# A change to a kernel

A Trainium2 kernel in raw Bass. Each change is traced through the code before it is run; then its result is given, and at the end why.

## The inputs

From the reference program:

~~~python
D_MODEL = 2048
BATCH = 1
SEQ = 256
DEPTH = 2
CHUNK = 64
Q_BLOCK = 128
N_EVEN = (DEPTH + 1) // 2
N_ODD = DEPTH // 2
FOX_HEADS = 8
FOX_HEAD_DIM = 128
FOX_WIDTH = FOX_HEADS * FOX_HEAD_DIM
LRU_WIDTH = 1024
LRU_BLOCKS = 8
LRU_CONV = 4
LRU_C = 8.0
SWA_Q_HEADS = 16
SWA_KV_HEADS = 2
SWA_HEAD_DIM = 64
SWA_WINDOW = 128
MLA_HEADS = 8
MLA_Q_RANK = 512
MLA_KV_RANK = 256
MLA_NOPE = 128
MLA_ROPE = 64
MLA_V = 128
ROPE_THETA = 10000.0
FFN_HIDDEN = -(-8 * D_MODEL // (3 * 256)) * 256
EVEN_IN = 3 * FOX_WIDTH + FOX_HEADS + 2 * LRU_WIDTH
EVEN_MIX = FOX_WIDTH + LRU_WIDTH
ODD_IN = SWA_Q_HEADS * SWA_HEAD_DIM + 2 * SWA_KV_HEADS * SWA_HEAD_DIM + MLA_Q_RANK + MLA_KV_RANK + MLA_ROPE
ODD_MIX = SWA_Q_HEADS * SWA_HEAD_DIM + MLA_HEADS * MLA_V
DEEPNORM_ALPHA = (2 * DEPTH) ** 0.25
DEEPNORM_BETA = (8 * DEPTH) ** -0.25
LN_EPS = 1e-5
RMS_EPS = 1e-6
kernel_name = 'hybrid_fox_rglru_swasink_mla_trunk'
~~~

The reference program's inputs, by name, type and shape:

~~~text
x: float32 [1, 256, 2048]
positions: int32 [1, 256]
ev_w_in: float32 [1, 2048, 5128]
ev_forget_bias: float32 [1, 8]
ev_conv_w: float32 [1, 4, 1024]
ev_conv_b: float32 [1, 1024]
ev_rgate_w: float32 [1, 8, 128, 128]
ev_rgate_b: float32 [1, 1024]
ev_igate_w: float32 [1, 8, 128, 128]
ev_igate_b: float32 [1, 1024]
ev_lru_lambda: float32 [1, 1024]
ev_w_out: float32 [1, 2048, 2048]
od_w_in: float32 [1, 2048, 2112]
od_sinks: float32 [1, 16]
od_q_norm: float32 [1, 512]
od_w_qb: float32 [1, 512, 1536]
od_kv_norm: float32 [1, 256]
od_w_kvb: float32 [1, 256, 2048]
od_w_out: float32 [1, 2048, 2048]
ln_mix_g: float32 [2, 2048]
ln_mix_b: float32 [2, 2048]
ffn_w_gate: float32 [2, 2048, 5632]
ffn_w_up: float32 [2, 2048, 5632]
ffn_w_down: float32 [2, 5632, 2048]
ln_ffn_g: float32 [2, 2048]
ln_ffn_b: float32 [2, 2048]
~~~

## The kernel

This version passes the check below. Parts that the changes do not touch are left out, as marked.

~~~python
from contextlib import ExitStack
import math
import concourse.bass as bass
from concourse import mybir
ALU = mybir.AluOpType
ACT = mybir.ActivationFunctionType
AX = mybir.AxisListType
F32 = mybir.dt.float32
F32R = mybir.dt.float32r
I32 = mybir.dt.int32
P = 128
T = 256
TT = T // P
D = 2048
KD = D // P
COLS = 512
UK = 2
SLOTS = 4
UNIT = UK * COLS
UPB = KD // UK
FOX_HEADS, FOX_W = 8, 1024
LRU_W, LRU_B, CONV = 1024, 8, 4
LRU_C = 8.0
SWA_Q, SWA_KV, SWA_DH = 16, 2, 64
MLA_H, QR_RANK, KV_RANK, NOPE, ROPE, MLA_V = 8, 512, 256, 128, 64, 128
THETA = 10000.0
FFN = 5632
KF = FFN // P
ALPHA = 4.0 ** 0.25
LN_EPS, RMS_EPS = 1e-5, 1e-6
NEG = -1.0e30
FFN_BLOCKS = FFN // COLS
DOWN_UNITS = KF // UK
STREAM = [
# ... lines 35 to 40 left out
SPAN = []
# ... lines 42 to 50 left out
UNITS = _u
TR_STEPS = [("x", 8), ("ln0", 8), ("gu0", 2 * FFN_BLOCKS), ("ln1", 8), ("rms", 3), ("kswa", 1), ("rope", 3),
            ("ln2", 8), ("gu1", 2 * FFN_BLOCKS)]
TR0, HI0 = {}, {}
_n = _h = 0
for _name, _c in TR_STEPS:
    TR0[_name], HI0[_name] = _n, _h
    _n += _c
    _h += 0 if _name in ("kswa", "rope") else _c
E_OUT_K = [8, 10, 0, 2, 4, 6, 12, 14]
O_OUT_HEAD = [(b, k) for ks in ((8, 10, 12, 14), (0, 2), (4, 6)) for b in range(2) for k in ks]
FOX = [("fox", j, t) for j in range(4) for t in range(2)]
ODD = [("mla", j, t) for j in range(4) for t in range(2)] + [("swa", j, t) for j in range(8) for t in range(2)]
FOX_STEPS, ODD_STEPS = len(FOX) + 3, len(ODD) + 3
FOX_AFTER = [j for j in range(16) if j % 4][:FOX_STEPS]
AHEAD_OF_CHUNK = [(), (0,), (1, 2), (3, 4, 5, 6, 7)]
# ... lines 67 to 71 left out
):
    ctx = ExitStack()
    with ctx:
        base = (nc.sbuf_base + 63) // 64 * 64
        top = [base]
        def place(name, shape, dt, at=None):
            size = 4
            for s in shape[1:]:
                size *= s
            off = top[0] if at is None else at
            if at is None:
                top[0] = off + (size + 31) // 32 * 32
            return nc.alloc_sbuf_tensor_at(name, shape, dt, offset=off)
        xTh = place("xTh", [P, KD, T], F32R)
        xTl = place("xTl", [P, KD, T], F32R)
        xres = place("xres", [P, TT, D], F32)
        raw = place("raw", [P, SLOTS, UNIT], F32)
        whi = place("whi", [P, SLOTS, UNIT], F32R)
# ... lines 90 to 96 left out
        gb = place("gb", [P, 2, D], F32)
        sg = place("sg", [P, TT, COLS], F32, g0)
        hbuf = place("hbuf", [P, TT, COLS], F32, g0 + 4 * TT * COLS)
        nlf = place("nlf", [P, TT, FOX_HEADS, P], F32, g0)
        rgd = place("rgd", [P, LRU_B, T], F32, g0 + 4 * TT * FOX_HEADS * P)
# ... lines 102 to 111 left out
        mx = place("mx", [P, 2, 2], F32)
        lsum = place("lsum", [P, 2, 2], F32)
        rl = place("rl", [P, 2, 2], F32)
        es = place("es", [P, 2, 2], F32)
        mix0 = top[0]
        qT = place("qT", [P, 8, T], F32)
        kT = place("kT", [P, 8, T], F32)
        vt = place("vt", [P, TT, FOX_W], F32)
        uT0 = top[0]
        uT = place("uT", [P, LRU_B, T + CONV - 1], F32)
        gT = place("gT", [P, LRU_B, T], F32)
        uc0 = top[0]
        uc = place("uc", [P, LRU_B, T], F32)
        rt = place("rt", [P, LRU_B, T], F32)
        it0 = top[0]
        it = place("it", [P, LRU_B, T], F32)
        rw0 = top[0]
        rw = place("rw", [P, LRU_B, P], F32)
        iw = place("iw", [P, LRU_B, P], F32)
        eTh = [place("eTh0", [P, 8, T], F32R, uc0), place("eTh1", [P, 8, T], F32R, uT0)]
        eTl = [place("eTl0", [P, 8, T], F32R, it0), place("eTl1", [P, 8, T], F32R, rw0)]
        cmask = place("cmask", [P, T], F32)
        tri = place("tri", [P, T], F32)
        wf = place("wf", [P, KD, FOX_HEADS], F32)
        wfh = place("wfh", [P, KD, P], F32R, g0)
        wfl = place("wfl", [P, KD, P], F32R, g0 + 4 * KD * P)
        fT = place("fT", [P, T], F32, uT0 + 4 * LRU_B * (T + CONV - 1))
        fb = place("fb", [P, FOX_HEADS], F32)
        cw = place("cw", [P, CONV, LRU_B], F32)
        cols = place("cols", [P, 4, LRU_B], F32)
        clam = place("clam", [P, 2, LRU_B], F32)
        lz = place("lz", [P, 6, LRU_B], F32)
        fz = place("fz", [P, 7, TT * FOX_HEADS], F32)
        cq = place("cq", [P, TT, FOX_HEADS], F32)
        assert top[0] <= nc.sbuf_usable_end, (top[0], nc.sbuf_usable_end)
        top[0] = mix0 + 4 * 8 * T
        qnT = place("qnT", [P, 8, T], F32)
        knT = place("knT", [P, 8, T], F32)
        qr0 = top[0]
        qr = place("qr", [P, TT, 10, ROPE], F32)
        qro = place("qro", [P, TT, 10, ROPE], F32)
        rtmp = place("rtmp", [P, 10, ROPE // 2], F32)
        cT0 = top[0]
        cTh = place("cTh", [P, 6, T], F32R)
        cTl = place("cTl", [P, 6, T], F32R)
        cqs = place("cqs", [P, TT, QR_RANK], F32)
        ckvs = place("ckvs", [P, TT, KV_RANK], F32)
        mTh = place("mTh", [P, 8, T], F32R, cT0)
        mTl = place("mTl", [P, 8, T], F32R, cT0 + 4 * 8 * T)
        sTh = place("sTh", [P, 4, T], F32R, qr0)
        sTl = place("sTl", [P, 4, T], F32R, qr0 + 4 * 4 * T)
        assert 2 * 4 * 4 * T <= cT0 - qr0 and 2 * 4 * 8 * T <= top[0] - cT0
        qrT = place("qrT", [P, 4, T], F32)
        krz = place("krz", [P, 2, T], F32)
        kvs = place("kvs", [P, TT, 2 * P], F32)
        kz = place("kz", [P, SWA_KV, 2, T], F32)
        vd = place("vd", [P, TT, SWA_KV, P], F32)
        vm = place("vm", [P, TT, MLA_H, MLA_V], F32)
        bmask = place("bmask", [P, 2, T], F32, m0)
        wmask = place("wmask", [P, 2, T], F32, m0 + 4 * 2 * T)
        bmr = place("bmr", [P, 2, T], F32R)
        wmr = place("wmr", [P, 2, T], F32R)
        pos_i = place("pos_i", [P, TT], I32)
        pos = place("pos", [P, TT], F32)
        invf = place("invf", [P, ROPE // 2], F32)
        trig = place("trig", [P, 6, TT, ROPE // 2], F32)
        sinks = place("sinks", [P, SWA_Q], F32)
        qkg = place("qkg", [P, 6], F32)
        rms = place("rms", [P, 4, 2 * TT], F32)
        assert top[0] <= nc.sbuf_usable_end, (top[0], nc.sbuf_usable_end)
        def bank(name):
            return ctx.enter_context(nc.psum_tensor(name, [P, COLS], F32))
        acc = [[bank(f"acc{p}{t}") for t in range(2)] for p in range(2)]
        misc = [bank(f"misc{n}") for n in range(4)]
        scb, trb = misc[0:2], misc[2:4]
        def sem(name):
            return ctx.enter_context(nc.semaphore(name))
        w_in = [sem(f"w_in{s}") for s in range(SLOTS)]
        w_hi = sem("w_hi")
        w_lo = sem("w_lo")
        w_used = sem("w_used")
        acc_free = [sem(f"acc_free{p}") for p in range(2)]
        tr_ready = sem("tr_ready")
        tr_hi = sem("tr_hi")
        tr_free = sem("tr_free")
        x_in = [sem(f"x_in{c}") for c in range(4)]
        y_ready = sem("y_ready")
        tile0_done = sem("tile0_done")
        res0_done = sem("res0_done")
        up0_done = sem("up0_done")
        h0_ready = sem("h0_ready")
        stats_done = [sem(f"stats_done{t}") for t in range(TT)]
        ln_var = sem("ln_var")
        ln_sd = sem("ln_sd")
        gb_in = sem("gb_in")
        out_done = sem("out_done")
        dv = sem("dv")
        av = sem("av")
        pv = sem("pv")
        consts = sem("consts")
        ev_in = sem("ev_in")
        od_in = sem("od_in")
        wf_in = sem("wf_in")
        wf_hi = sem("wf_hi")
        wf_split = sem("wf_split")
        f_ready = sem("f_ready")
        f_copied = sem("f_copied")
        f_neg = sem("f_neg")
        f_exp = sem("f_exp")
        f_log = sem("f_log")
        f_rep = sem("f_rep")
        c_ready = sem("c_ready")
        c_done = sem("c_done")
        lam_x = sem("lam_x")
        lam_e = sem("lam_e")
        lam_done = sem("lam_done")
        conv_done = sem("conv_done")
        gates_ready = sem("gates_ready")
        gates_free = sem("gates_free")
        rg_t = sem("rg_t")
        rg_at = sem("rg_at")
        rg_var = sem("rg_var")
        rg_sq = sem("rg_sq")
        rg_h = sem("rg_h")
        rg_out = sem("rg_out")
        rg_hi = sem("rg_hi")
        rg_lo = sem("rg_lo")
        sc_ready = sem("sc_ready")
        nm_ready = sem("nm_ready")
        ex_ready = sem("ex_ready")
        pr_ready = sem("pr_ready")
        pt_ready = sem("pt_ready")
        pt_copied = sem("pt_copied")
        o_ready = sem("o_ready")
        o_hi = sem("o_hi")
        o_lo = sem("o_lo")
        masks_r = sem("masks_r")
        sq_done = sem("sq_done")
        rms_var = sem("rms_var")
        rms_sd = sem("rms_sd")
        c_norm = sem("c_norm")
        rope_out = sem("rope_out")
        trig_arg = sem("trig_arg")
        trig_done = sem("trig_done")
        block = ctx.enter_context(nc.Block())
        def at(unit, i=0, per=0):
            return unit % SLOTS, i * (per // SLOTS) + unit // SLOTS
        def number(u):
            return u[1] * SLOTS + u[0]
        def span_of(unit, i=0, per=0):
            return SPAN[i * per + unit] if isinstance(i, int) else UNIT
        def uses(b):
            return b // 2
        SCALES = {"fox": P ** -0.5, "swa": SWA_DH ** -0.5, "mla": (NOPE + ROPE) ** -0.5}
        def out_parts(unit):
            kind, j, t = unit
            if kind == "fox":
                return [(slice(0, P), eTh[0], eTl[0], 2 * j, 2 * j + 2, slice(0, 2 * P))]
            if kind == "mla":
                return [(slice(0, P), mTh, mTl, 2 * j, 2 * j + 2, slice(0, 2 * P))]
            hi, lo, k = (sTh, sTl, j) if j < 4 else (xTh, xTl, j)
            return [(slice(g * 64, g * 64 + 64), hi, lo, k, k + 1, slice(g * P, (g + 1) * P)) for g in range(2)]
        def wmat(w, l):
            return w[l].rearrange("(k p) n -> p k n", p=P)
        @block.sync
        def _(sp):
            def load(u, src, width=COLS, kts=UK):
                slot, rounds = u
                if not (isinstance(rounds, int) and rounds == 0):
                    sp.wait_ge(w_lo, number(u) - SLOTS + 1)
                dst = raw[:, slot, 0:kts * width].rearrange("p (k n) -> p k n", k=kts)
                sp.dma_start(dst, src).then_inc(w_in[slot], 16)
            def load_x(c):
                cs = slice(c * COLS, (c + 1) * COLS)
                sp.dma_start(xres[:, :, cs], x[0].rearrange("(t p) n -> p t n", p=P)[:, :, cs]).then_inc(x_in[c], 16)
            load_x(0)
            ev_in_w = wmat(ev_w_in, 0)
            f0 = 3 * FOX_W
            for name, c0 in (("e_u", f0 + FOX_HEADS), ("e_q", 0), ("e_k", FOX_W), ("e_v", 2 * FOX_W),
                             ("e_g", f0 + FOX_HEADS + LRU_W)):
                for b in range(2):
                    for j in range(UPB):
                        load(at(UNIT0[name] + b * UPB + j),
                             ev_in_w[:, j * UK:(j + 1) * UK, c0 + b * COLS:c0 + (b + 1) * COLS])
                        if name == "e_u" and b == 0 and j < 3:
                            load_x(j + 1)
            def ffn(l):
                gate, up, down = wmat(ffn_w_gate, l), wmat(ffn_w_up, l), wmat(ffn_w_down, l)
                with sp.Fori(0, FFN_BLOCKS) as i:
                    for b, w in enumerate((gate, up)):
                        for j in range(UPB):
                            load(at(UNIT0[f"gu{l}"] + b * UPB + j, i, 2 * UPB),
                                 w[:, j * UK:(j + 1) * UK, bass.ds(i * COLS, COLS)])
                with sp.Fori(0, 2) as i:
                    for b in range(2):
                        for j in range(DOWN_UNITS):
                            load(at(UNIT0[f"down{l}"] + b * DOWN_UNITS + j, i, 2 * DOWN_UNITS),
                                 down[:, j * UK:(j + 1) * UK, bass.ds(i * (2 * COLS) + b * COLS, COLS)])
            w = wmat(ev_w_out, 0)
            for b in range(4):
                for j, k in enumerate(E_OUT_K):
                    load(at(UNIT0["e_out"] + b * UPB + j), w[:, k:k + UK, b * COLS:(b + 1) * COLS])
            ffn(0)
            w = wmat(od_w_in, 0)
            kv0 = SWA_Q * SWA_DH
            cq0 = kv0 + 2 * SWA_KV * SWA_DH
            for name, c0, width in (("o_ckv", cq0 + QR_RANK, KV_RANK + ROPE), ("o_cq", cq0, QR_RANK),
                                    ("o_kv", kv0, cq0 - kv0)):
                for j in range(UPB):
                    load(at(UNIT0[name] + j), w[:, j * UK:(j + 1) * UK, c0:c0 + width], width)
            qb = wmat(od_w_qb, 0)
            hw = NOPE + ROPE
            def load_heads(u, k, off, width):
                slot = u[0]
                sp.wait_ge(w_lo, number(u) - SLOTS + 1)
                src = qb[:, k, :].rearrange("p (h n) -> p h n", n=hw)[:, :, off:off + width]
                sp.dma_start(raw[:, slot, 0:MLA_H * width].rearrange("p (h n) -> p h n", n=width),
                             src).then_inc(w_in[slot], 16)
            for k in range(QR_RANK // P):
                load_heads(at(UNIT0["qb_nope"] + k), k, 0, NOPE)
            for k in range(QR_RANK // P):
                load_heads(at(UNIT0["qb_rope"] + k), k, NOPE, ROPE)
            kvb = wmat(od_w_kvb, 0)
            for b in range(4):
                load(at(UNIT0["kvb"] + b), kvb[:, :, b * COLS:(b + 1) * COLS])
            for b in range(2):
                for j in range(UPB):
                    load(at(UNIT0["o_q"] + b * UPB + j), w[:, j * UK:(j + 1) * UK, b * COLS:(b + 1) * COLS])
            w = wmat(od_w_out, 0)
            for j, (b, k) in enumerate(O_OUT_HEAD + [(b, j * UK) for b in range(2, 4) for j in range(UPB)]):
                load(at(UNIT0["o_out"] + j), w[:, k:k + UK, b * COLS:(b + 1) * COLS])
            ffn(1)
            for n in range(8):
                t, c = n // 4, n % 4
                sp.wait_ge(y_ready, 3 * 8 + n + 1)
                sp.dma_start(out[0, t * P:(t + 1) * P, c * COLS:(c + 1) * COLS],
                             xres[:, t, c * COLS:(c + 1) * COLS]).then_inc(out_done, 16)
            sp.wait_ge(out_done, 8 * 16)
        @block.gpsimd
        def _(pool):
            chain = [0]
            def link(ins):
                chain[0] += 1
                ins.then_inc(pv, 1)
                pool.wait_ge(pv, chain[0])
            link(pool.memset(ident[:], 0.0))
            link(pool.affine_select(out=ident[:], in_=ident[:], compare_op=ALU.not_equal, fill=1.0, base=0,
                                    pattern=[[-1, P]], channel_multiplier=1))
            pool.sem_inc(consts, 1)
            vec = lambda w: w[0].rearrange("(n p) -> p n", p=P)
            f0 = 3 * FOX_W
            pool.dma_start(wf[:], wmat(ev_w_in, 0)[:, :, f0:f0 + FOX_HEADS]).then_inc(wf_in, 16)
            for dst, src in (
                (fb[:], ev_forget_bias[0:1, :].broadcast_to([P, FOX_HEADS])),
                (cols[:, 3, :], vec(ev_lru_lambda)),
                (cols[:, 0, :], vec(ev_conv_b)),
                (cols[:, 1, :], vec(ev_rgate_b)),
                (cols[:, 2, :], vec(ev_igate_b)),
                (cw[:, 0, :], ev_conv_w[0, 0].rearrange("(n p) -> p n", p=P)),
                (cw[:, 1, :], ev_conv_w[0, 1].rearrange("(n p) -> p n", p=P)),
                (cw[:, 2, :], ev_conv_w[0, 2].rearrange("(n p) -> p n", p=P)),
# ... lines 373 to 387 left out
            def gains(g, b, l):
                pool.dma_start(gb[:, 0, :], g[l:l + 1, :].broadcast_to([P, D])).then_inc(gb_in, 16)
                pool.dma_start(gb[:, 1, :], b[l:l + 1, :].broadcast_to([P, D])).then_inc(gb_in, 16)
            pool.wait_ge(sc_ready, len(FOX))
            pool.wait_ge(rg_h, 1)
            gains(ln_mix_g, ln_mix_b, 0)
            pool.wait_ge(tr_ready, TR0["gu0"] + 2 * FFN_BLOCKS)
            gains(ln_ffn_g, ln_ffn_b, 0)
            pool.wait_ge(w_used, BLOCK_END[BLOCK0["down0"] + 3])
# ... lines 397 to 416 left out
            gains(ln_mix_g, ln_mix_b, 1)
            pool.wait_ge(tr_ready, TR0["gu1"] + 2 * FFN_BLOCKS)
            gains(ln_ffn_g, ln_ffn_b, 1)
        @block.tensor
        def _(pe):
            mm = nc.tensor.matmul
            def unit_ready(u):
                pe.wait_ge(w_lo, number(u) + 1)
            def rows_unit(u, pair, k0, first, last, src=(xTh, xTl), width=COLS, kts=UK, tiles=(0, 1), first_tile=None):
                unit_ready(u)
                s = u[0]
# ... lines 428 to 439 left out
            def cols_unit(u, pair, k0, first, last, src=(xTh, xTl)):
                unit_ready(u)
                s = u[0]
                for kk in range(UK):
                    for c in range(4):
                        wh, wl = (w[:, s, kk * COLS + c * P:kk * COLS + (c + 1) * P] for w in (whi, wlo))
                        xh, xl = (a[:, k0 + kk, :] for a in src)
                        o = acc[pair][c // 2][:, (c % 2) * T:(c % 2 + 1) * T]
                        mm(o, wh, xh, start=first and kk == 0 and c % 2 == 0, stop=False, skip_group_check=True)
                        mm(o, wl, xh, start=False, stop=False, skip_group_check=True)
                        ins = mm(o, wh, xl, start=False, stop=last and kk == UK - 1, skip_group_check=True)
                ins.then_inc(w_used, 1)
            def open_block(b, i=0, per=0):
                before = uses(b) + i * (per // 2)
                if not (isinstance(before, int) and before == 0):
                    pe.wait_ge(acc_free[b % 2], before)
            def block_of(unit_fn, u0, b, i=0, per_u=0, per_b=0, n_units=UPB, after=None, before=None, src=None,
                         head=None, tail=0, **kw):
                open_block(b, i, per_b)
                def one(j, **tiles):
                    s_, k0 = src(j) if src else ((xTh, xTl), j * UK)
                    unit_fn(at(u0 + j, i, per_u), b % 2, k0, j == 0, j == n_units - 1, src=s_, **kw, **tiles)
                if head:
                    turn, n0 = head
                    turn(0, 0)
                    pe.wait_ge(tr_free, n0 + 1)
                    one(0, tiles=(0,))
                    one(1, tiles=(0,))
                    turn(0, 1)
                    pe.wait_ge(tr_free, n0 + 2)
                    one(0, tiles=(1,))
                    turn(1, 0)
                    turn(1, 1)
                    one(1, tiles=(1,))
                for j in range(2 if head else 0, n_units - tail):
                    if before:
                        before(j)
                    one(j)
                    if after:
                        after(j)
                for t in range(TT if tail else 0):
                    for j in range(n_units - tail, n_units):
                        if before and t == 0:
                            before(j)
                        one(j, tiles=(t,))
            def transposes(n, parts, parity=None):
                if not (isinstance(n, int) and n < 2):
                    pe.wait_ge(tr_free, n - 1)
                dst = trb[n % 2 if parity is None else parity]
                for q, src in enumerate(parts):
                    ins = nc.tensor.transpose(dst[:, q * P:(q + 1) * P], src, ident[:])
                ins.then_inc(tr_ready, 1)
            def turned(n0, arrived, by_tile):
                def turn(c, t):
                    arrived(2 * c + t)
                    transposes(n0 + 2 * c + t, [xres[:, t, (4 * c + q) * P:(4 * c + q + 1) * P] for q in range(4)])
                def before(j):
                    if j == 0:
                        turn(0, 0)
                        turn(0, 1)
                    if j % 2 == 0:
                        pe.wait_ge(tr_free, n0 + j + 2)
                    elif j < 6:
                        turn((j + 1) // 2, 0)
                        turn((j + 1) // 2, 1)
                return dict(before=before, head=(turn, n0) if by_tile else None)
            def normalised(y0):
                return lambda n: pe.wait_ge(y_ready, y0 + n + 1)
            def attention_step(n0, units, s, scores, values):
                N = len(units)
                if s < N:
                    n = n0 + s
                    if s >= 2:
                        pe.wait_ge(ex_ready, n - 1)
                    scores(units[s], scb[n % 2], (units[s][2] + 1) * P)
                if 2 <= s < N + 2:
                    n = n0 + s - 2
                    kind, j, t = units[s - 2]
                    pe.wait_ge(pr_ready, n + 1)
                    if s >= 3:
                        pe.wait_ge(pt_copied, n)
                    for g in range(2):
                        for k in range(t + 1):
                            q = g * (t + 1) + k
                            ins = nc.tensor.transpose(trb[0][:, q * P:(q + 1) * P],
                                                      p_sb[:, n % 2, g, k * P:(k + 1) * P], ident[:])
                    ins.then_inc(pt_ready, 1)
                if 3 <= s < N + 3:
                    n = n0 + s - 3
                    kind, j, t = units[s - 3]
                    pe.wait_ge(pt_copied, n + 1)
                    if s >= 4:
                        pe.wait_ge(o_lo, n)
                    for g in range(2):
                        for k in range(t + 1):
                            ins = mm(trb[1][:, g * P:(g + 1) * P], values(units[s - 3], g, k),
                                     pT[:, n % 2, g * (t + 1) + k, :], start=k == 0, stop=k == t)
                    ins.then_inc(o_ready, 1)
            pe.wait_ge(consts, 1)
            for b in range(2):
                block_of(cols_unit, UNIT0["e_u"] + b * UPB, BLOCK0["e_u"] + b,
                         **(turned(TR0["x"], lambda n: pe.wait_ge(x_in[n // 2], 16), False) if b == 0 else {}))
            pe.wait_ge(wf_split, 1)
            for k in range(KD):
                mm(scb[0][:, 0:T], wfh[:, k, :], xTh[:, k, :], start=k == 0, stop=False)
                mm(scb[0][:, 0:T], wfl[:, k, :], xTh[:, k, :], start=False, stop=False)
                ins = mm(scb[0][:, 0:T], wfh[:, k, :], xTl[:, k, :], start=False, stop=k == KD - 1)
            ins.then_inc(f_ready, 1)
            def f_turned(j):
                if j == 0:
                    pe.wait_ge(f_copied, 1)
                    for t in range(TT):
                        ins = nc.tensor.transpose(scb[1][:, t * P:(t + 1) * P], fT[:, t * P:(t + 1) * P], ident[:])
                    ins.then_inc(f_ready, 1)
            def cumulative(j):
                if j == 2:
                    pe.wait_ge(consts, 2)
                    pe.wait_ge(f_log, 1)
                    lf = fz[:, 6, :].rearrange("p (t h) -> p t h", t=TT)
                    mm(scb[1][:, 0:8], tri[:, 0:P], lf[:, 0, :], start=True, stop=True)
                    mm(scb[1][:, 8:16], tri[:, P:T], lf[:, 0, :], start=True, stop=False)
                    mm(scb[1][:, 8:16], tri[:, 0:P], lf[:, 1, :], start=False, stop=True).then_inc(c_ready, 1)
            for b, after in enumerate((f_turned, cumulative)):
                block_of(cols_unit, UNIT0["e_q"] + b * UPB, BLOCK0["e_q"] + b, after=after)
            def gates(n):
                pe.wait_ge(conv_done, n + 1)
                if n == 0:
                    pe.wait_ge(c_done, 1)
                if n >= 2:
                    pe.wait_ge(gates_free, n - 1)
                mm(scb[n % 2][:, 0:T], rw[:, n, :], uc[:, n, :], start=True, stop=True)
                mm(scb[n % 2][:, T:2 * T], iw[:, n, :], uc[:, n, :], start=True, stop=True).then_inc(gates_ready, 1)
            block_of(cols_unit, UNIT0["e_k"], BLOCK0["e_k"], after=gates)
            block_of(cols_unit, UNIT0["e_k"] + UPB, BLOCK0["e_k"] + 1)
            for b in range(2):
                block_of(rows_unit, UNIT0["e_v"] + b * UPB, BLOCK0["e_v"] + b)
            def fox_scores(unit, bank_, W):
                kind, j, t = unit
                for g in range(2):
                    h = 2 * j + g
                    o = bank_[:, g * T:g * T + W]
                    mm(o, qT[:, h, t * P:(t + 1) * P], kT[:, h, 0:W], start=True, stop=False)
                    if t == 1:
                        mm(bank_[:, g * T + P:g * T + T], nlf[:, 1, h, :], tri[:, 0:P], start=False, stop=False,
                           skip_group_check=True)
                    ins = mm(o, nlf[:, 0, h, :], tri[:, 0:W], start=False, stop=True)
                ins.then_inc(sc_ready, 1)
            def fox_values(unit, g, k):
                h = 2 * unit[1] + g
                return vt[:, k, h * P:(h + 1) * P]
            def fox_after(b):
                def after(j):
                    if b * UPB + j in FOX_AFTER:
                        s = FOX_AFTER.index(b * UPB + j)
                        if s == 0:
                            pe.wait_ge(f_rep, 1)
                            pe.wait_ge(gates_free, 8)
                            pe.wait_ge(acc_free[BLOCK0["e_v"] % 2], uses(BLOCK0["e_v"]) + 1)
                            pe.wait_ge(acc_free[1 - BLOCK0["e_v"] % 2], uses(BLOCK0["e_v"]) + 1)
                        attention_step(0, FOX, s, fox_scores, fox_values)
                return after
            for b in range(2):
                block_of(cols_unit, UNIT0["e_g"] + b * UPB, BLOCK0["e_g"] + b, after=fox_after(b))
            def e_out_ready(j):
                if j == 0:
                    pe.wait_ge(rg_lo, 1)
                if j == 2:
                    pe.wait_ge(o_lo, len(FOX))
                if j == 6:
                    pe.wait_ge(rg_lo, 2)
            with pe.Fori(0, 2) as i:
                for b in range(2):
                    block_of(rows_unit, UNIT0["e_out"] + b * UPB, BLOCK0["e_out"] + b, i=i, per_u=2 * UPB, per_b=2,
                             before=e_out_ready if b == 0 else None, first_tile=tile0_done, tail=SLOTS,
                             src=lambda j: ((eTh[E_OUT_K[j] // 8], eTl[E_OUT_K[j] // 8]), E_OUT_K[j] % 8))
            def ffn(l, y0):
                u0, b0, t0 = UNIT0[f"gu{l}"], BLOCK0[f"gu{l}"], TR0[f"gu{l}"]
                def hidden(i):
                    for t in range(TT):
                        if t == 0:
                            pe.wait_ge(h0_ready, i + (l * FFN_BLOCKS + 1))
                        else:
                            pe.wait_ge(acc_free[1], i + uses(b0 + 1) + 1)
                        transposes(i * 2 + (t0 + t), [hbuf[:, t, q * P:(q + 1) * P] for q in range(4)],
                                   (t0 + t) % 2)
                def body(i, first):
                    block_of(rows_unit, u0, b0, i=i, per_u=2 * UPB, per_b=2,
                             **(turned(TR0[f"ln{2 * l}"], normalised(y0), True) if first else
                                dict(after=lambda j: hidden(i - 1) if j == 1 else None)))
                    block_of(rows_unit, u0 + UPB, b0 + 1, i=i, per_u=2 * UPB, per_b=2, first_tile=up0_done)
                body(0, True)
# ... lines 631 to 634 left out
                def last_hidden(j):
                    if j == DOWN_UNITS - 2:
                        pe.wait_ge(tr_free, t0 + 2 * FFN_BLOCKS)
                with pe.Fori(0, 2) as i:
                    for b in range(2):
                        block_of(rows_unit, UNIT0[f"down{l}"] + b * DOWN_UNITS, BLOCK0[f"down{l}"] + b,
                                 n_units=DOWN_UNITS, i=i, per_u=2 * DOWN_UNITS, per_b=2,
                                 before=last_hidden, src=lambda j: ((hTh, hTl), j * UK), first_tile=tile0_done,
                                 tail=SLOTS)
            ffn(0, 0)
            def compressed(j):
                m = j - 4
                if 0 <= m < 3:
                    b = BLOCK0["o_cq"]
                    pe.wait_ge(acc_free[b % 2], uses(b) + 1)
                    if m == 2:
                        pe.wait_ge(c_norm, 1)
                    transposes(TR0["rms"] + m, [
                        cqs[:, t, k * P:(k + 1) * P] if k < 4 else ckvs[:, t, (k - 4) * P:(k - 3) * P]
                        for k in (2 * m, 2 * m + 1) for t in range(TT)])
            for name, width in (("o_ckv", KV_RANK + ROPE), ("o_cq", QR_RANK), ("o_kv", 2 * SWA_KV * SWA_DH)):
                block_of(rows_unit, UNIT0[name], BLOCK0[name], width=width,
                         **(turned(TR0["ln1"], normalised(8), True) if name == "o_ckv" else {}),
                         after=compressed if name == "o_kv" else None)
            pe.wait_ge(tr_free, TR0["rms"] + 2)
            b = BLOCK0["qb_nope"]
            open_block(b)
# ... lines 662 to 674 left out
            pe.wait_ge(acc_free[b % 2], uses(b) + 1)
            transposes(TR0["kswa"], [kvs[:, t, v * P:(v + 1) * P] for v in range(2) for t in range(TT)])
            b = BLOCK0["qb_rope"]
            open_block(b)
            for k in range(QR_RANK // P):
                rows_unit(at(UNIT0["qb_rope"] + k), b % 2, k, k == 0, k == QR_RANK // P - 1, src=(cTh, cTl), kts=1)
            pe.wait_ge(tr_free, TR0["rms"] + 3)
            for b in range(4):
                u, blk = at(UNIT0["kvb"] + b), BLOCK0["kvb"] + b
# ... lines 684 to 686 left out
                for g in range(2):
                    for k in range(UK):
                        wh, wl = (w[:, s, k * COLS + g * T:k * COLS + g * T + P] for w in (whi, wlo))
                        xh, xl = cTh[:, 4 + k, :], cTl[:, 4 + k, :]
                        o = acc[blk % 2][0][:, g * T:(g + 1) * T]
# ... lines 692 to 694 left out
                for t in range(TT):
                    for k in range(UK):
                        wh, wl = (w[:, s, k * COLS:(k + 1) * COLS].rearrange("p (g n) -> p g n", g=2)[:, :, P:T]
                                  for w in (whi, wlo))
                        xh, xl = (a[:, 4 + k, t * P:(t + 1) * P] for a in (cTh, cTl))
# ... lines 700 to 704 left out
            def rope_turned():
                pe.wait_ge(rope_out, 1)
                for m in range(3):
                    transposes(TR0["rope"] + m, [qro[:, t, 2 * c:2 * c + 2, :].rearrange("p a b -> p (a b)")
                                                 for c in range(2 * m, min(2 * m + 2, 5)) for t in range(TT)])
            def odd_scores(unit, bank_, W):
# ... lines 711 to 727 left out
            def odd_values(unit, g, k):
                kind, j, t = unit
                if kind == "swa":
                    return vd[:, k, 2 * j // (SWA_Q // SWA_KV), :]
                return vm[:, k, 2 * j + g, :]
            def odd_step(s):
                if s == 0:
                    pe.wait_ge(tr_free, TR0["rope"] + 3)
                    pe.wait_ge(masks_r, 1)
                    for p in range(2):
# ... lines 738 to 745 left out
            def after_query_unit(b):
                return lambda j: rope_turned() if (b, j) == (0, 0) else odd_step(b * UPB + j - 1)
            for b in range(2):
                block_of(cols_unit, UNIT0["o_q"] + b * UPB, BLOCK0["o_q"] + b, after=after_query_unit(b))
            b0 = BLOCK0["o_out"]
            steps = 2 * UPB - 1
            for j, (b, k) in enumerate(O_OUT_HEAD):
                if k == 8:
                    open_block(b0 + b)
# ... lines 755 to 765 left out
            for b in range(2, 4):
                block_of(rows_unit, UNIT0["o_out"] + b * UPB, b0 + b, first_tile=tile0_done, tail=SLOTS,
                         src=lambda j: ((mTh, mTl), j * UK - 8) if j >= 4 else ((sTh, sTl), j * UK) if j < 2
                         else ((xTh, xTl), j * UK))
            assert steps == ODD_STEPS, steps
            ffn(1, 16)
        @block.scalar
        def _(act):
            chain = [0]
            activate = nc.scalar.activation
            def link(ins):
                chain[0] += 1
                ins.then_inc(av, 1)
                act.wait_ge(av, chain[0])
            def high(u, span=UNIT):
                slot, rounds = u
                act.wait_ge(w_in[slot], rounds * 16 + 16)
                if not (isinstance(rounds, int) and rounds == 0):
                    act.wait_ge(w_used, number(u) - (SLOTS - 1))
                activate(whi[:, slot, 0:span], raw[:, slot, 0:span], ACT.Copy).then_inc(w_hi, 1)
            def ahead(u0, j, i=0, per=0):
                if not (isinstance(i, int) and i * per + u0 + j + SLOTS >= UNITS):
                    high(at(u0 + j + SLOTS, i, per), span_of(u0 + j + SLOTS, i, per))
            def split_out(n, dst, parity=None):
                act.wait_ge(tr_ready, n + 1)
                activate(dst, trb[n % 2 if parity is None else parity][:].rearrange("p (k t) -> p k t", k=4),
                         ACT.Copy).then_inc(tr_hi, 1)
            def stream_high(n0, c, t):
                split_out(n0 + 2 * c + t, xTh[:, 4 * c:4 * c + 4, t * P:(t + 1) * P])
            def first_block(n0, u0):
                for c in range(4):
                    for t in range(TT):
                        stream_high(n0, c, t)
                    if c < 2:
                        high(at(2 * c))
                        high(at(2 * c + 1))
                    for j in AHEAD_OF_CHUNK[c]:
                        if j == 6:
                            forget_high()
                        ahead(u0, j)
            def ln_root(l, t):
                act.wait_ge(ln_var, 2 * l + t + 1)
                activate(lnv[:, 1, t:t + 1], lnv[:, 0, t:t + 1], ACT.Sqrt).then_inc(ln_sd, 1)
# ... lines 809 to 824 left out
            def read_cols(b, dst, func=ACT.Copy, scale=1.0):
                act.wait_ge(w_used, BLOCK_END[b])
                for k in range(2):
                    ins = activate(dst(k), acc[b % 2][k][:].rearrange("p (c t) -> p c t", c=2), func, scale=scale)
                ins.then_inc(acc_free[b % 2], 1)
            def forget_high():
                act.wait_ge(wf_in, 16)
                act.wait_ge(consts, 2)
                activate(wfh[:, :, 0:FOX_HEADS], wf[:], ACT.Copy).then_inc(wf_hi, 1)
            for b in range(2):
                if b == 0:
                    first_block(TR0["x"], UNIT0["e_u"])
                else:
                    for j in range(UPB):
                        ahead(UNIT0["e_u"] + b * UPB, j)
                read_cols(BLOCK0["e_u"] + b, lambda k: uT[:, 4 * b + 2 * k:4 * b + 2 * k + 2, CONV - 1:])
            for b in range(2):
                for j in range(UPB):
# ... lines 843 to 849 left out
                    if b == 1 and j == 2:
                        act.wait_ge(f_log, 1)
                        activate(nlf[:].rearrange("p t h q -> p (t h) q"),
                                 fz[:, 6, :].unsqueeze(2).broadcast_to([P, TT * FOX_HEADS, P]),
                                 ACT.Copy, scale=-1.0).then_inc(f_rep, 1)
                read_cols(BLOCK0["e_q"] + b, lambda k: qT[:, 4 * b + 2 * k:4 * b + 2 * k + 2, :], scale=SCALES["fox"])
            for b in range(2):
                for j in range(UPB):
# ... lines 858 to 872 left out
                    if b == 1 and j >= 4:
                        for n in (2 * j - 8, 2 * j - 7):
                            ins = activate(uT[:, n, 0:T], rt[:, n, :], ACT.Exp, scale=clam[:, 1, n:n + 1])
                        if j == 7:
                            ins.then_inc(rg_at, 1)
                read_cols(BLOCK0["e_k"] + b, lambda k: kT[:, 4 * b + 2 * k:4 * b + 2 * k + 2, :])
            for b in range(2):
                for j in range(UPB):
# ... lines 881 to 886 left out
                for t in range(TT):
                    ins = activate(vt[:, t, b * COLS:(b + 1) * COLS], acc[blk % 2][t][:], ACT.Copy)
                ins.then_inc(acc_free[blk % 2], 1)
            def attention_step(n0, units, s):
                N = len(units)
                if 2 <= s < N + 2:
# ... lines 893 to 897 left out
                    W = 2 * (t + 1) * P
# ... lines 899 to 908 left out
                if s < N:
# ... lines 910 to 914 left out
                    W = (t + 1) * P
# ... lines 916 to 923 left out
            for b in range(2):
                for j in range(UPB):
                    if b * UPB + j in FOX_AFTER:
                        attention_step(0, FOX, FOX_AFTER.index(b * UPB + j))
                    ahead(UNIT0["e_g"] + b * UPB, j)
                read_cols(BLOCK0["e_g"] + b, lambda k: gT[:, 4 * b + 2 * k:4 * b + 2 * k + 2, :],
                          ACT.Gelu_apprx_tanh)
                act.wait_ge(rg_out, b + 1)
# ... lines 932 to 934 left out
            def ffn(l):
                u0, b0, t0 = UNIT0[f"gu{l}"], BLOCK0[f"gu{l}"], TR0[f"gu{l}"]
                def hidden(i):
                    for t in range(TT):
                        split_out(i * 2 + (t0 + t), hTh[:, bass.ds(i * 4, 4), t * P:(t + 1) * P],
                                  (t0 + t) % 2)
                def body(i, first):
                    if first:
                        ln_block(2 * l, TR0[f"ln{2 * l}"], u0 - SLOTS, u0)
                    else:
                        for j in range(UPB):
# ... lines 946 to 962 left out
            ffn(0)
            ln_block(1, TR0["ln1"], UNIT0["o_ckv"] - SLOTS, UNIT0["o_ckv"])
            b = BLOCK0["o_ckv"]
            act.wait_ge(w_used, BLOCK_END[b])
# ... lines 967 to 986 left out
            act.wait_ge(masks_r, 1)
            for t, scratch in enumerate((p_sb, s_sb)):
                ins = activate(scratch[:, 0, :, :].rearrange("p a b -> p (a b)"), acc[b % 2][t][:], ACT.Square,
                               accum_out=rms[:, 0, t:t + 1])
# ... lines 991 to 994 left out
            for j in range(UPB - 1):
                m = j - 4
                if m >= 0:
                    n = TR0["rms"] + m
                    act.wait_ge(tr_ready, n + 1)
                    for k in range(2):
# ... lines 1001 to 1020 left out
            for b in range(2):
                read_cols(BLOCK0["qb_nope"] + b, lambda k: qnT[:, 4 * b + 2 * k:4 * b + 2 * k + 2, :],
                          scale=SCALES["mla"])
            ahead(UNIT0["qb_nope"], 3)
# ... lines 1025 to 1040 left out
            for b in range(2):
                for j in range(UPB):
                    if b * UPB + j >= 1:
                        attention_step(len(FOX), ODD, b * UPB + j - 1)
                    ahead(UNIT0["o_q"] + b * UPB, j)
                read_cols(BLOCK0["o_q"] + b, lambda k: qT[:, 4 * b + 2 * k:4 * b + 2 * k + 2, :], scale=SCALES["swa"])
            for j in range(4 * UPB - SLOTS):
                if 2 * UPB - 1 + j < ODD_STEPS:
# ... lines 1049 to 1055 left out
        def _(dve):
            chain = [0]
            v = nc.vector
            def link(ins):
                chain[0] += 1
                ins.then_inc(dv, 1)
                dve.wait_ge(dv, chain[0])
            def low(u, span=UNIT):
                slot = u[0]
                dve.wait_ge(w_hi, number(u) + 1)
                v.tensor_tensor(wlo[:, slot, 0:span], raw[:, slot, 0:span], whi[:, slot, 0:span].bitcast(F32),
                                ALU.subtract).then_inc(w_lo, 1)
            def ahead(u0, j, i=0, per=0):
                if not (isinstance(i, int) and i * per + u0 + j + SLOTS >= UNITS):
                    low(at(u0 + j + SLOTS, i, per), span_of(u0 + j + SLOTS, i, per))
            def rest_out(parity, h, hi, dst):
                dve.wait_ge(tr_hi, h + 1)
                v.tensor_tensor(dst, trb[parity][:].rearrange("p (k t) -> p k t", k=4),
                                hi.bitcast(F32), ALU.subtract).then_inc(tr_free, 1)
            def stream_low(n0, h0, n):
                t, c = n % 2, n // 2
                at_ = (slice(None), slice(4 * c, 4 * c + 4), slice(t * P, (t + 1) * P))
                rest_out((n0 + n) % 2, h0 + n, xTh[at_], xTl[at_])
            def log1p_of(e, y, q, s, out_):
                link(v.tensor_scalar(y, e, 2.0, None, ALU.add))
                link(v.reciprocal(y, y))
                link(v.tensor_tensor(s, e, y, ALU.mult))
                link(v.tensor_tensor(q, s, s, ALU.mult))
                link(v.tensor_scalar(y, q, 1.0 / (2 * LOG1P_TERMS + 1), None, ALU.mult))
                for k in range(LOG1P_TERMS - 1, 0, -1):
                    link(v.scalar_tensor_tensor(out=y, in0=y, scalar=1.0 / (2 * k + 1), in1=q,
                                                op0=ALU.add, op1=ALU.mult))
                link(v.scalar_tensor_tensor(out=y, in0=y, scalar=1.0, in1=s, op0=ALU.add, op1=ALU.mult))
                link(v.tensor_scalar(out_, y, 2.0, None, ALU.mult))
            def first_block(n0, h0, u0):
                for c in range(4):
                    stream_low(n0, h0, 2 * c)
                    stream_low(n0, h0, 2 * c + 1)
                    if c < 2:
                        low(at(2 * c))
                        low(at(2 * c + 1))
                    for j in AHEAD_OF_CHUNK[c]:
                        if j == 6:
                            forget_low()
                        ahead(u0, j)
            def conv(n):
                link(v.tensor_scalar(uc[:, n, :], uT[:, n, 0:T], cw[:, 0, n:n + 1], cols[:, 0, n:n + 1],
                                     ALU.mult, ALU.add))
                for k in range(1, CONV):
                    ins = v.scalar_tensor_tensor(out=uc[:, n, :], in0=uT[:, n, k:k + T], scalar=cw[:, k, n:n + 1],
                                                 in1=uc[:, n, :], op0=ALU.mult, op1=ALU.add)
                    if k < CONV - 1:
                        link(ins)
                ins.then_inc(conv_done, 1)
            def forget_low():
                dve.wait_ge(wf_hi, 1)
                v.tensor_tensor(wfl[:, :, 0:FOX_HEADS], wf[:], wfh[:, :, 0:FOX_HEADS].bitcast(F32),
                                ALU.subtract).then_inc(wf_split, 1)
            first_block(TR0["x"], HI0["x"], UNIT0["e_u"])
            for j in range(UPB):
                ahead(UNIT0["e_u"] + UPB, j)
# ... lines 1117 to 1157 left out
            def decayed(m):
                n = m // 2
                if m % 2 == 0:
                    dve.wait_ge(rg_t, n // 2 + 1)
                    link(v.tensor_scalar(rgd[:, n, :], gT[:, n, :], 1.0, None, ALU.add))
                    link(v.reciprocal(rgd[:, n, :], rgd[:, n, :]))
                else:
                    link(v.scalar_tensor_tensor(out=gT[:, n, :], in0=gT[:, n, :], scalar=2.0, in1=rgd[:, n, :],
                                                op0=ALU.mult, op1=ALU.mult))
                    ins = v.tensor_scalar(gT[:, n, :], gT[:, n, :], 1e-34, None, ALU.max)
                    if n == 7:
                        ins.then_inc(rg_var, 1)
# ... lines 1170 to 1191 left out
            def attention_step(n0, units, s, scores):
                N = len(units)
                if s < N:
                    n = n0 + s
                    kind, j, t = units[s]
                    W = (t + 1) * P
# ... lines 1198 to 1204 left out
                if 1 <= s < N + 1:
                    n = n0 + s - 1
                    kind, j, t = units[s - 1]
                    W = (t + 1) * P
# ... lines 1209 to 1224 left out
            def fox_masked(unit, n, W):
                kind, j, t = unit
                for g in range(2):
                    h = 2 * j + g
                    ins = v.scalar_tensor_tensor(out=s_sb[:, n % 2, g, 0:W], in0=scb[n % 2][:, g * T:g * T + W],
                                                 scalar=cq[:, t, h:h + 1], in1=cmask[:, T - W:T],
                                                 op0=ALU.add, op1=ALU.add)
                link(ins)
                return s_sb[:, n % 2, :, 0:W]
            def odd_masked(unit, n, W):
                return scb[n % 2][:].rearrange("p (g k) -> p g k", g=2)[:, :, 0:W]
# ... lines 1236 to 1248 left out
            def residual(b, c, phase, t):
                pair, cs = b % 2, slice(c * COLS, (c + 1) * COLS)
                if t == 0:
                    dve.wait_ge(tile0_done, 4 * phase + c + 1)
                else:
                    dve.wait_ge(w_used, BLOCK_END[b])
                done, count = (res0_done, 4 * phase + c + 1) if t == 0 else (acc_free[pair], uses(b) + 1)
                v.scalar_tensor_tensor(out=xres[:, t, cs], in0=xres[:, t, cs], scalar=ALPHA, in1=acc[pair][t][:],
                                       op0=ALU.mult, op1=ALU.add).then_inc(done, 1)
                dve.wait_ge(done, count)
                v.bn_stats(stats[:, t, c, :], xres[:, t, cs]).then_inc(stats_done[t], 1)
            def residual_block(u0, b, c, phase, n_units, ln=None):
                for j in range(n_units - SLOTS):
# ... lines 1262 to 1273 left out
            class LayerNorm:
                def __init__(self, l, order):
                    self.l, self.order, self.rooted = l, order, [False, False]
                def moments(self, t):
                    dve.wait_ge(stats_done[t], 4 * (self.l + 1))
                    link(v.bn_aggr(mv[:, t, :], stats[:, t, :, :].rearrange("p a b -> p (a b)")))
                    v.tensor_scalar(lnv[:, 0, t:t + 1], mv[:, t, 1:2], LN_EPS, None, ALU.add).then_inc(ln_var, 1)
                def affine(self, n):
                    t, c = self.order(n)
                    cs = slice(c * COLS, (c + 1) * COLS)
                    if n == 0:
                        dve.wait_ge(gb_in, 32 * (self.l + 1))
                    link(v.scalar_tensor_tensor(out=xres[:, t, cs], in0=xres[:, t, cs], scalar=mv[:, t, 0:1],
                                                in1=gb[:, 0, cs], op0=ALU.subtract, op1=ALU.mult))
                    if not self.rooted[t]:
                        self.rooted[t] = True
                        dve.wait_ge(ln_sd, 2 * self.l + t + 1)
                        link(v.reciprocal(lnv[:, 2, t:t + 1], lnv[:, 1, t:t + 1]))
                    v.scalar_tensor_tensor(out=xres[:, t, cs], in0=xres[:, t, cs], scalar=lnv[:, 2, t:t + 1],
                                           in1=gb[:, 1, cs], op0=ALU.mult, op1=ALU.add).then_inc(y_ready, 1)
            def ln_block(ln, n0, h0, u0):
# ... lines 1295 to 1318 left out
            def by_columns(n):
                return n % 2, n // 2
            def by_rows(n):
                return n // 4, n % 4
# ... lines 1323 to 1325 left out
            def ffn(l):
                u0, b0, t0, h0 = UNIT0[f"gu{l}"], BLOCK0[f"gu{l}"], TR0[f"gu{l}"], HI0[f"gu{l}"]
                def hidden(i):
                    for t in range(TT):
                        at_ = (slice(None), bass.ds(i * 4, 4), slice(t * P, (t + 1) * P))
                        rest_out((t0 + t) % 2, i * 2 + (h0 + t), hTh[at_], hTl[at_])
                def body(i, first):
                    if first:
                        ln_block(norms[2 * l], TR0[f"ln{2 * l}"], HI0[f"ln{2 * l}"], u0)
                    else:
                        for j in range(UPB):
# ... lines 1337 to 1342 left out
                    if not first:
                        dve.wait_ge(tr_ready, i * 2 + t0)
                    for t, done in enumerate((h0_ready, acc_free[1])):
                        if t == 0:
                            dve.wait_ge(up0_done, i + (l * FFN_BLOCKS + 1))
# ... lines 1348 to 1359 left out
            ffn(0)
            ln_block(norms[1], TR0["ln1"], HI0["ln1"], UNIT0["o_ckv"])
            for j in range(UPB - 1):
                ahead(UNIT0["o_cq"], j)
# ... lines 1364 to 1399 left out
            for j in range(UPB):
                m = j - 4
                if 0 <= m < 3:
                    n = TR0["rms"] + m
                    dve.wait_ge(tr_hi, HI0["rms"] + m + 1)
                    for k in range(2):
# ... lines 1406 to 1411 left out
            for j in range(4):
                ahead(UNIT0["qb_nope"], j)
            dve.wait_ge(tr_ready, TR0["kswa"] + 1)
            for h in range(SWA_KV):
                bank_ = trb[TR0["kswa"] % 2]
                v.tensor_copy(kz[0:64, h, 0, :], bank_[0:64, h * T:(h + 1) * T])
                ins = v.tensor_copy(kz[64:P, 1 - h, 1, :], bank_[64:P, h * T:(h + 1) * T])
# ... lines 1419 to 1424 left out
            H = ROPE // 2
# ... lines 1426 to 1440 left out
            for b in range(2):
                for j in range(UPB):
                    if (b, j) == (0, 0):
                        for m in range(3):
                            n = TR0["rope"] + m
                            dve.wait_ge(tr_ready, n + 1)
                            if m < 2:
# ... lines 1448 to 1475 left out
_INS = ['x', 'positions', 'ev_w_in', 'ev_forget_bias', 'ev_conv_w', 'ev_conv_b', 'ev_rgate_w', 'ev_rgate_b',
# ... lines 1477 to 1479 left out
_OUTS = [((1, 256, 2048), 'float32')]
def kernel(**inputs):
# ... lines 1482 to 1487 left out
    for name in _INS:
        a = _np.ascontiguousarray(inputs[name])
        arrays[f"in_{name}_dram"] = a
        args.append(nc.dram_tensor(f"in_{name}_dram", a.shape, _mybir.dt.from_np(a.dtype), kind="ExternalInput").ap())
    for i, (shape, dtype) in enumerate(_OUTS):
        dt = _mybir.dt.from_np(_np.dtype(dtype))
        args.append(nc.dram_tensor(f"out_{i}_dram", shape, dt, kind="ExternalOutput").ap())
# ... lines 1495 to 1499 left out
~~~

## The check

Each version is built for the chip and then run in the instruction-level simulator with its race detector on. The run must end, and the outputs must be finite and agree with the reference within bounds. A version can fail by a data race, a semaphore race, a deadlock, NaN or inf, wrong values, a read of memory that it has not written, or a refusal by the build. The simulator fills memory that was never written with NaN and refuses most reads of bytes that still belong to an earlier tile.

## Change 1, to the kernel above

~~~diff
--- before.py
+++ after.py
@@ -194,6 +194,7 @@
         tr_ready = sem("tr_ready")
         tr_hi = sem("tr_hi")
         tr_free = sem("tr_free")
+        x0_in = sem("x0_in")
         x_in = [sem(f"x_in{c}") for c in range(4)]
         y_ready = sem("y_ready")
         tile0_done = sem("tile0_done")
@@ -284,7 +285,8 @@
             def load_x(c):
                 cs = slice(c * COLS, (c + 1) * COLS)
                 sp.dma_start(xres[:, :, cs], x[0].rearrange("(t p) n -> p t n", p=P)[:, :, cs]).then_inc(x_in[c], 16)
-            load_x(0)
+            for t, arrived in enumerate((x0_in, x_in[0])):
+                sp.dma_start(xres[:, t, 0:COLS], x[0, t * P:(t + 1) * P, 0:COLS]).then_inc(arrived, 16)
             ev_in_w = wmat(ev_w_in, 0)
             f0 = 3 * FOX_W
             for name, c0 in (("e_u", f0 + FOX_HEADS), ("e_q", 0), ("e_k", FOX_W), ("e_v", 2 * FOX_W),
@@ -536,9 +538,11 @@
                                      pT[:, n % 2, g * (t + 1) + k, :], start=k == 0, stop=k == t)
                     ins.then_inc(o_ready, 1)
             pe.wait_ge(consts, 1)
+            def x_arrived(n):
+                pe.wait_ge(x0_in if n == 0 else x_in[n // 2], 16)
             for b in range(2):
                 block_of(cols_unit, UNIT0["e_u"] + b * UPB, BLOCK0["e_u"] + b,
-                         **(turned(TR0["x"], lambda n: pe.wait_ge(x_in[n // 2], 16), False) if b == 0 else {}))
+                         **(turned(TR0["x"], x_arrived, False) if b == 0 else {}))
             pe.wait_ge(wf_split, 1)
             for k in range(KD):
                 mm(scb[0][:, 0:T], wfh[:, k, :], xTh[:, k, :], start=k == 0, stop=False)
~~~

### Trace

1. Hunks in diff order.
 - Hunk 1 adds one semaphore, `x0_in`, before the list `x_in`.
 - Hunk 2 replaces `load_x(0)` on the sync queue with two DMAs, for t = 0 and t = 1. They write `xres[:, t, 0:COLS]` and increment `x0_in` and `x_in[0]` by 16 each.
 - Hunk 3 adds `x_arrived(n)` on TensorE and passes it to `turned` in place of the lambda that waited on `x_in[n // 2]`.

2. Semaphore supply and names. The printed `sem(...)` lines add up to 75: 16 through `x_in`, 27 through `out_done`, 30 through `pv`, 50 through `gates_free`, 67 through `o_lo`, 75 through `trig_done`. The new total is 76, and the Trainium skill's overview gives 256 per NeuronCore. The f-string yields "x_in0" to "x_in3", and the new name is "x0_in", so no two names coincide. The handle is made in the enclosing scope before `nc.Block()`, so both engine functions see it.

3. Are the two DMAs well formed, and do they cover the old one? The old transfer wrote `xres[:, :, 0:512]` from rows t*128+p. The new one for t = 0 reads `x[0, 0:128, 0:512]` and writes `xres[:, 0, 0:512]`. For t = 1 it reads `x[0, 128:256, 0:512]` and writes `xres[:, 1, 0:512]`. Every side is [128, 512] float32. The same slicing form appears in the output store `out[0, t * P:(t + 1) * P, ...]`. Inside a partition, tile 0 takes bytes 0 to 2047 of `xres` and tile 1 takes bytes 8192 to 10239. They are disjoint, and together equal the old destination.

4. Increments against waits. `enumerate((x0_in, x_in[0]))` gives t = 0 `x0_in` and t = 1 `x_in[0]`. Each receives exactly one increment of 16. The DMA page of the Trainium skill says only the full 16 means all data has landed, and that two in-flight DMAs sharing a semaphore can satisfy a wait early. Had both pieces incremented `x_in[0]`, a wait for 16 could have passed on a mix. Here each has its own, so a value of 16 identifies one transfer.

5. Do the TensorE waits match the tile they guard? `turn(c, t)` calls `arrived(2 * c + t)` and then transposes `xres[:, t, (4 * c + q) * P:...]` for q = 0 to 3.
 - n = 0 (c 0, t 0): waits `x0_in` ≥ 16, reads tile 0, columns 0 to 511.
 - n = 1 (c 0, t 1): 1 // 2 = 0, waits `x_in[0]` ≥ 16, reads tile 1, columns 0 to 511.
 - n = 2 and 3: `x_in[1]`, written by `load_x(1)` for both tiles.
 - n = 7 (c 3, t 1): `x_in[3]`, from `load_x(3)`.
 `by_tile` is still False, so `head` is None and `before(0)` makes turns (0,0) and (0,1) in that order. No read precedes its own wait.

6. Can tile 1 land before tile 0 and mislead anything? Completion order between DMAs is not guaranteed. If `x_in[0]` reaches 16 first, TensorE still holds at `x0_in` for n = 0. If `x0_in` comes first, the transpose of tile 0 runs while tile 1 is still arriving in other bytes. Both orders are covered.

7. Other readers of those bytes: does somebody depend on `x_in[0]` meaning both tiles? In printed code, VectorE touches `xres` first in `residual`, after `tile0_done` for t = 0 or `w_used` for t = 1. TensorE raises these from matmuls issued long after both its waits, and by way of `rows_unit`, which is partly left out. TensorE's n = 0 wait on `x0_in` precedes those matmuls, so tile 0's arrival is carried on. No printed wait on `x_in` exists outside TensorE. Left-out lines could hold another, and nothing is inferred from them.

8. Progress. Neither new DMA waits before issue; both head the sync queue. `load_x(1)` to `load_x(3)` still follow the first three e_u loads, as `j < 3` gives c = 1, 2, 3. The unit loads follow with unchanged `w_lo` waits, of which the first four (rounds 0) have none. TensorE's wait on `x0_in` therefore has a producer that depends on nothing.

9. Weighing. The riskiest new access is the transpose of `xres[:, 0, 0:512]`, no longer covered by `x_in[0]`. It closes with `pe.wait_ge(x0_in if n == 0 else x_in[n // 2], 16)`, matched to the t = 0 DMA. No fault was found, so the forecast is a pass.

Verdict before the run: it passes the check (chance of passing: 96 in 100).

### Result

The version passed the check.

## Why change 1 passed

A near version failed with a semaphore race:

~~~text
SemaphoreRace: PE (I-1690) waits for semaphore $112 x_in0 >= 16, which can be met by SP (I-135) (incremented it to 16) and also by SP (I-136) (incremented it to 32): on hardware the wait may pass after either.
~~~

From that version to this one:

~~~diff
--- before.py
+++ after.py
@@ -195,4 +195,5 @@
         tr_hi = sem("tr_hi")
         tr_free = sem("tr_free")
+        x0_in = sem("x0_in")
         x_in = [sem(f"x_in{c}") for c in range(4)]
         y_ready = sem("y_ready")
@@ -285,6 +286,6 @@
                 cs = slice(c * COLS, (c + 1) * COLS)
                 sp.dma_start(xres[:, :, cs], x[0].rearrange("(t p) n -> p t n", p=P)[:, :, cs]).then_inc(x_in[c], 16)
-            for t in range(TT):
-                sp.dma_start(xres[:, t, 0:COLS], x[0, t * P:(t + 1) * P, 0:COLS]).then_inc(x_in[0], 16)
+            for t, arrived in enumerate((x0_in, x_in[0])):
+                sp.dma_start(xres[:, t, 0:COLS], x[0, t * P:(t + 1) * P, 0:COLS]).then_inc(arrived, 16)
             ev_in_w = wmat(ev_w_in, 0)
             f0 = 3 * FOX_W
@@ -539,5 +540,5 @@
             pe.wait_ge(consts, 1)
             def x_arrived(n):
-                pe.wait_ge(x_in[n // 2], 32 if n == 1 else 16)
+                pe.wait_ge(x0_in if n == 0 else x_in[n // 2], 16)
             for b in range(2):
                 block_of(cols_unit, UNIT0["e_u"] + b * UPB, BLOCK0["e_u"] + b,
~~~

The risky place is TensorE's first wait on the loads of `x`. `turn(0, 0)` transposes `xres[:, 0, ...]` while the t = 1 DMA may still be in flight, so its wait must be met by the t = 0 DMA alone.

`for t, arrived in enumerate((x0_in, x_in[0]))` gives each transfer its own semaphore. `pe.wait_ge(x0_in if n == 0 else x_in[n // 2], 16)` then reads the matching one: n = 0 takes `x0_in`, n = 1 takes `x_in[0]`, each incremented once by 16.

The near version sent both DMAs to `x_in[0]` and waited for 16 at n = 0 and 32 at n = 1. The message names the wait `x_in0 >= 16` and says it can be met by SP (I-135), which took the count to 16, and also by SP (I-136), which took it to 32. The n = 0 wait thus did not identify tile 0's transfer; the 32 is not the wait complained of.

The message says only that the wait may pass after either increment; the rule behind it stands on the Trainium skill's DMA page: when two DMAs in flight share one semaphore, engine completions of the later can fill the count of the earlier, so a wait meant for the earlier alone needs a semaphore that the later does not increment, unless the later's increment is ordered after that wait or after the increments that it counts. Here it was ordered after neither. On a chip the near version could transpose a partly landed tile 0 (not run).

The trace in hindsight. The outcome was reached by the right cause. Step 4 decided it: it described the near version's fault, "Had both pieces incremented `x_in[0]`, a wait for 16 could have passed on a mix". Step 5 matched each wait to its tile. The recount agrees: 75 semaphores plus one, tile 1 at bytes 8192 to 10239, one increment of 16 on each semaphore. Step 7 rested partly on left-out lines for other waits on `x_in` and for `rows_unit`, and said so; in the simulator the pass settles that doubt, as no race was reported.

To carry over. When one DMA is split into pieces that are waited for separately, check that no two pieces in flight increment the same semaphore if any wait asks for less than their total and an increment that it does not count is ordered neither after that wait nor after the increments that it counts; the same DMA page wants one semaphore per in-flight slot.
